# A change to a kernel

A Trainium2 kernel in Tile. Each change is traced through the code before it is run; then its result is given, and at the end why.

## The inputs

From the reference program:

~~~python
D_MODEL = 1024
BATCH = 1
SEQ = 256
DEPTH = 2
GRID_W = 64
ROPE_THETA = 10000.0
EPS = 1e-6
Q_BLOCK = 128
MLA_HEADS = 8
MLA_Q_LORA = 256
MLA_KV_LORA = 128
MLA_NOPE = 64
MLA_ROPE = 32
MLA_V = 64
MLA_QK = MLA_NOPE + MLA_ROPE
GQA_HEADS = 8
GQA_KV_HEADS = 2
GQA_HEAD_DIM = 64
POOL_WINDOWS = (2, 4, 8, 16)
POOL_GROUPS = 4
POOL_GROUP = 128
POOL_WIDTH = POOL_GROUPS * POOL_GROUP
N_BRANCH = 3
MLA_OUT = MLA_HEADS * MLA_V
GQA_OUT = GQA_HEADS * GQA_HEAD_DIM
D_FF = 2816
CONV_W = 3
IN_SIZES = (MLA_Q_LORA, MLA_KV_LORA, MLA_ROPE,
            GQA_HEADS * GQA_HEAD_DIM, GQA_KV_HEADS * GQA_HEAD_DIM, GQA_KV_HEADS * GQA_HEAD_DIM,
            POOL_WIDTH, N_BRANCH * D_MODEL)
IN_WIDTH = (MLA_Q_LORA + MLA_KV_LORA + MLA_ROPE
            + (GQA_HEADS + 2 * GQA_KV_HEADS) * GQA_HEAD_DIM
            + POOL_WIDTH + N_BRANCH * D_MODEL)
PLE_DIM = 256
HEAD_DIM = 64
DIFF_HEADS = 4
DSA_HEADS = 8
IDX_HEADS = 8
IDX_DIM = 64
TOPK_MAX = 256
N_GROUPS = 4
D_EXPERT = 256
def setup_inputs(seed=0):
    out = dict(first_inputs(seed))
    for name, value in second_inputs(seed + 1).items():
        if name != "x":
            out[name + "_2"] = value
    return out
def setup_inputs(seed=0):
    import zlib
    import numpy as np
    out = dict(_drawn_inputs(seed))
    spreads = {}
    factors = {'mla_q_norm_g': 2.944,
     'mla_q_head_g': 2.921,
     'mla_k_head_g': 2.713,
     'gqa_q_head_g': 3.018,
     'gqa_k_head_g': 2.96,
     'ffn_conv_b': 2.801,
     'diff_subln_g_2': 8.0,
     'ln1_g_2': 2.866,
     'ln1_b_2': 2.937,
     'b_route_group_2': 8.0,
     'b_route_expert_2': 8.0,
     'ln2_g_2': 3.539,
     'ln2_b_2': 3.038}
    for name, (base, spread) in spreads.items():
        noise = np.random.default_rng([zlib.crc32(name.encode()), seed]).standard_normal(out[name].shape)
        drawn = base * np.exp(spread * noise) if base else spread * noise
        out[name] = __import__('jax').numpy.asarray(drawn.astype(out[name].dtype))
    for name, factor in factors.items():
        out[name] = (out[name] * factor).astype(out[name].dtype)
    return out
~~~

## The kernel

This version passes the check below. Parts that the changes do not touch are left out, as marked.

~~~python
import math
from contextlib import ExitStack, nullcontext
import numpy as np
import concourse.bass as bass
import concourse.tile as tile
from concourse import mybir
F32 = mybir.dt.float32
F32R = mybir.dt.float32r
I32 = mybir.dt.int32
AF = mybir.ActivationFunctionType
ALU = mybir.AluOpType
AX = mybir.AxisListType
PSUM = bass.MemoryType.PSUM
P = 128
S = 256
D = 1024
DEPTH = 2
# ... lines 18 to 22 left out
CAP = 32
TOPK = 64
C_ID, C_CM, C_TRI, C_IOTA, C_THR = 0, 128, 512, 640, 672
C_CCM, C_SSM, C_CCG, C_SSG, C_INVF, C_EDGE, C_OWN = 680, 744, 808, 936, 1064, 1080, 1144
C_N = 1148
T_AN, T_FN, T_PS, T_CW, T_CB, T_QN, T_KVN, T_SUB, T_LG, T_LB = 0, 8, 16, 20, 152, 196, 198, 199, 200, 208
# ... lines 29 to 31 left out
WIDE = {"w_in": (D, 4768), "mla_w_uq": (256, 768), "mla_w_ukv": (128, 1024), "w_branch_mla": (512, D),
        "w_branch_gqa": (512, D), "w_branch_pool": (512, D), "w_out": (D, D), "ffn_w_up": (D, 2 * DFF),
        "ffn_w_down": (DFF, D), "w_in_2": (D, 5704), "w_branch_diff_2": (512, D), "w_branch_dsa_2": (512, D),
        "w_out_2": (D, D)}
BLOCKS = {n: [(0, D, 2)] for n in ("w_out", "w_out_2", "ffn_w_down")}
# ... lines 37 to 43 left out
class Merge:
# ... lines 45 to 47 left out
    def gate(self, b, cb):
        def f():
            net = self.net
            g = self.g[b, cb] = net.big([P, 4, S], name="gate")
            def done(j, ps):
                net.nc.scalar.activation(g[:, 2 * j:2 * j + 2], ps, AF.Tanh, scale=0.5)
            net.proj_feat(self.xf, self.wg, 8, self.c0 + 1024 * b + 512 * cb, done)
        return f
    def add(self, b, cb):
        def f():
# ... lines 58 to 60 left out
            first, last = b == self.order[0], b == self.order[-1]
            if first:
                self.m[cb] = net.big([P, 4, S], name="m")
            if last and self.parts is None:
                self.parts = net.new_h()
            def done(j, ps):
                g = self.g[b, cb][:, 2 * j:2 * j + 2]
                m = self.m[cb][:, 2 * j:2 * j + 2]
                if first:
                    nc.vector.scalar_tensor_tensor(m, g, 1.0, ps, op0=ALU.add, op1=ALU.mult)
                    return
                u = net.t2([P, 2, S])
                nc.vector.scalar_tensor_tensor(u, g, 1.0, ps, op0=ALU.add, op1=ALU.mult)
                nc.gpsimd.tensor_add(m, m, u)
                if last:
                    hh, ll = (p[:, 4 * cb + 2 * j:4 * cb + 2 * j + 2] for p in self.parts)
                    nc.scalar.activation(hh, m, AF.Copy, scale=0.5)
                    nc.vector.scalar_tensor_tensor(ll, m, 0.5, hh.bitcast(F32), op0=ALU.mult, op1=ALU.subtract)
            net.proj_feat(lambda k: (o[0][:, k], o[1][:, k]), w, 4, 512 * cb, done)
        return f
class Net:
    def __init__(self, ctx, tc, ins, out, ring=6, hl=4, nb4=13, dbg=None):
        self.tc, self.nc, self.i, self.out, self.dbg = tc, tc.nc, ins, out, dbg or {}
# ... lines 84 to 86 left out
        self.hl = pool("hl", hl)
        self.b4 = pool("b4", nb4)
        self.b2 = pool("b2", 10)
        self.xp = pool("xp", 1)
        self.tp = pool("tp", 2)
        self.acc = pool("acc", 4, space=PSUM)
        self.w = pool("w", 4, space=PSUM)
        self.n = 0
# ... lines 95 to 102 stand in the diff
    def big(self, shape, dt=F32, name="b"):
        return self.b4.tile(shape, dt, tag="b4", name=self.nm(name))
    def tmp(self, tag, shape, dt=F32, bufs=None):
        return self.tp.tile(shape, dt, tag=tag, name=self.nm(tag), **({"bufs": bufs} if bufs else {}))
    def small(self, shape):
        n = math.prod(shape[1:]) * 4
        assert n in (256, 512)
        return self.tmp(f"s{n}", shape, bufs={256: 7, 512: 10}[n])
    def t2(self, shape, dt=F32):
        return self.b2.tile(shape, dt, tag="b2", name=self.nm("t2"))
    def pacc(self):
        return self.acc.tile([P, 512], F32, tag="acc", name=self.nm("acc"))
    def pw(self):
        return self.w.tile([P, 512], F32, tag="w", name=self.nm("w"))
    def load_raw(self, src, shape):
        t = self.ring.tile([P, 2048], F32, tag="ring", name=self.nm("ring"))
# ... lines 119 to 121 left out
    def load(self, src):
        if self.ahead:
            want, v = self.ahead.pop(0)
            assert want == src, (want, src)
            return v
        return self.load_raw(self.block(src), src[2::2])
    def block(self, src):
        (name, l), k0, nk, c0, n = src
        rows, cols = WIDE[name]
        assert (c0, n, nk) in BLOCKS[name], (name, c0, n, nk)
        at = (l * cols + c0) * rows + k0 * P * n
        ap = self.i[name]
        return bass.AP(tensor=ap.tensor, offset=ap.offset + at, ap=[[nk * n, P], [1, nk * n]])
    def load_ahead(self, srcs):
        for src in srcs:
            self.ahead.append((src, self.load_raw(self.block(src), src[2::2])))
    def new_parts(self):
# ... lines 139 to 144 stand in the diff
        out = []
        step = -(-a // -(-a * per // 1024))
        for k in range(0, a, step):
            m = min(step, a - k)
            hv, lv = (t[:, :m * per].rearrange("p (a b) -> p a b", a=m) for t in self.new_parts())
            nc.scalar.copy(hv, v[:, k:k + m])
# ... lines 151 to 156 stand in the diff
        mm(out, a[0], b[1], start=False, stop=False)
        mm(out, a[1], b[0], start=False, stop=stop)
    def flush(self):
        todo, self.todo = self.todo, []
        for f in todo:
            f()
    def proj_tok(self, xs, w, nk, c0, n, done):
        acc = [self.pacc() for _ in range(2)]
        step = min(4, nk)
        for k0 in range(0, nk, step):
            u = self.unit((w, k0, step, c0, n))
# ... lines 168 to 173 left out
    def proj_feat(self, x, w, nk, c0, done):
        n = 2048 // nk
        for c in range(0, 512, n):
            u = self.unit((w, 0, nk, c0 + c, n))
# ... lines 178 to 182 left out
    def feat_pair(self, ps, x, u, c, cut=1):
        n = S // cut
        for t in range(cut):
            for f in range(2):
                for k in range(len(u)):
                    wt = [part[:, c + f * P:c + (f + 1) * P] for part in u[k]]
                    self.mm3(ps[:, f * S + t * n:f * S + (t + 1) * n], wt, [v[:, t * n:(t + 1) * n] for v in x(k)],
                             k == 0, k == len(u) - 1)
    def proj_full(self, xs, srcs, nu, done):
        acc = [[self.pacc() for _ in range(2)] for _ in range(2)]
# ... lines 193 to 198 left out
    def full_step(self, acc, xs, srcs, steps, nu):
        us = [self.unit(srcs(i)) for i in steps]
        for t in range(2):
            for i, u in zip(steps, us):
                for c in range(2):
                    for k in range(2):
                        wt = [part[:, c * 512:(c + 1) * 512] for part in u[k]]
                        self.mm3(acc[t][c], xs(2 * i + k, t), wt, i == 0 and k == 0, i == nu - 1 and k == 1)
    def to_parts(self, hh, ll, ps, scale=None):
        nc = self.nc
        if scale is None:
            nc.scalar.copy(hh, ps)
            nc.vector.tensor_sub(ll, ps, hh.bitcast(F32))
            return
        if not isinstance(ps, list):
            hh, ll, ps, scale = [hh], [ll], [ps], [scale]
        for h, p, s in zip(hh, ps, scale):
            nc.scalar.activation(h, p, AF.Identity, scale=s)
        for h, lo, p, s in zip(hh, ll, ps, scale):
            nc.vector.scalar_tensor_tensor(lo, p, s, h.bitcast(F32), op0=ALU.mult, op1=ALU.subtract)
    def new_h(self):
        h = self.xp.tile([P, 8, S], F32R, tag="hH", name=self.nm("hH"))
        lo = self.xp.tile([P, 8, S], F32R, tag="hL", name=self.nm("hL"))
        return h, lo
    def transpose_x(self, src, gcol=None):
        nc = self.nc
        hh, ll = self.new_h()
        for t in range(2):
            sl = slice(t * P, (t + 1) * P)
            for j in range(2):
                ps = self.pw().rearrange("p (a b) -> p a b", a=4)
                for a in range(4):
                    c = 4 * j + a
                    nc.tensor.transpose(ps[:, a], src(t)[:, c * P:(c + 1) * P], self.ident)
                if gcol is None:
                    self.to_parts(hh[:, 4 * j:4 * j + 4, sl], ll[:, 4 * j:4 * j + 4, sl], ps)
                else:
                    self.to_parts([hh[:, 4 * j + a, sl] for a in range(4)], [ll[:, 4 * j + a, sl] for a in range(4)],
                                  [ps[:, a] for a in range(4)], [gcol[:, 4 * j + a:4 * j + a + 1] for a in range(4)])
        return hh, ll
    def rms_transpose(self, gcol):
        nc = self.nc
        xn = []
        for t in range(2):
            ss = self.tmp("ss", [P, 2], bufs=2)
            rs = self.tmp("rs", [P, 1], bufs=2)
# ... lines 245 to 251 left out
            for n in range(2):
                sl = slice(n * 512, (n + 1) * 512)
# ... lines 254 to 261 left out
        self.ident = c[:, C_ID:C_ID + P]
# ... lines 263 to 275 left out
        r = self.cp.tile([P, R_N], F32, tag="rows", name=self.nm("rows"))
        self.bcast_row(r, self.i["rows"], l * R_N, R_N)
        return r
    def softmax_T(self, lq, rk, scale, mask=None):
        nc = self.nc
        ps = self.pw()
# ... lines 282 to 286 left out
        nm = self.tmp("nm", [P, 2], bufs=4)
# ... lines 288 to 293 left out
        else:
            src = self.t2([P, 512])
            for t in range(2):
                sl = slice(off[t], off[t] + nk[t])
# ... lines 298 to 300 left out
        for t in range(2):
            sl = slice(off[t], off[t] + nk[t])
# ... lines 303 to 305 left out
    def normalise(self, pr, su, causal):
# ... lines 307 to 309 left out
        for t in range(2):
            sl = (slice(0, P) if t == 0 else slice(P, P + S)) if causal else slice(t * S, t * S + S)
# ... lines 312 to 314 left out
        ps = self.pw()
# ... lines 316 to 330 left out
        nc.gpsimd.tensor_scalar(dst, src, eps, None, op0=ALU.add)
        nc.gpsimd.tensor_tensor(dst, dst, self.half[:, :dst.shape[-1]], op=ALU.pow)
    def evac(self, dst, src):
        self.nev += 1
        if self.nev % 2:
            self.nc.scalar.copy(dst, src)
        else:
            self.nc.vector.tensor_copy(dst, src)
    def pair_out(self, pts, vs, causal, hh, ll):
        nc = self.nc
        ps = self.pw()
# ... lines 342 to 353 left out
        for _, n, i in order:
            seqs[n][i]()
    def first_layer(self, l):
        nc, i = self.nc, self.i
        ft = self.ft[:, l]
        rows = self.row_params(l)
# ... lines 360 to 362 left out
        hh, ll = self.rms_transpose(ft[:, T_AN:T_AN + 8])
        xs = lambda k, t: (hh[:, k, t * P:(t + 1) * P], ll[:, k, t * P:(t + 1) * P])
        xf = lambda k: (hh[:, k], ll[:, k])
        def tables(cc, ss, n, g, gs):
            t1 = self.small([P, 2, n])
            t2 = self.small([P, 2, n])
# ... lines 369 to 380 left out
        def rope(dst, src, tab, t, nh, half, bt, add):
            t1, t2 = tab
# ... lines 383 to 388 left out
        rs = self.tmp("mrs", [P, 2, 3], bufs=1)
# ... lines 390 to 426 left out
        def gqa_q(t, ps):
# ... lines 428 to 438 left out
            def f():
                tr = self.pw()
# ... lines 441 to 444 left out
        def gqa_kv(t, ps):
# ... lines 446 to 455 left out
            def f():
                tr = self.pw()
# ... lines 458 to 467 left out
        def head_T(dst, src, t):
            def f():
                tr = self.pw()
# ... lines 471 to 518 left out
        def pool_branch():
            po.extend(self.big([P, 4, S], F32R, "po") for _ in range(2))
            pb = self.big([P, 4, 272], name="pb")
            pc = self.big([P, 3, 272], name="pc")
            add = nc.gpsimd.tensor_add
# ... lines 524 to 594 left out
    def ffn(self, l):
        nc, i = self.nc, self.i
        ft = self.ft[:, l]
        hh, ll = self.rms_transpose(ft[:, T_FN:T_FN + 8])
# ... lines 599 to 603 left out
        def up(j):
# ... lines 605 to 610 left out
            for g in range(2):
# ... lines 612 to 616 left out
                for f in range(2):
                    o, u = cv[g][:, f], ps[g][:, f * S:(f + 1) * S]
                    nc.vector.scalar_tensor_tensor(o[:, 1:], u[:, :S - 1], tap(0, f), o[:, 1:], op0=ALU.mult, op1=ALU.add)
                    nc.vector.scalar_tensor_tensor(o[:, :S - 1], u[:, 1:], tap(2, f), o[:, :S - 1], op0=ALU.mult,
                                                   op1=ALU.add)
# ... lines 622 to 625 left out
            self.mark = nc.vector.tensor_sub(a[:, 1], cv[0], a[:, 0].bitcast(F32)).ins
            parts[j] = a
        def down(*js):
            def xs(k, t):
                a = parts[k // 2]
                return a[:, 0, k % 2, t * P:(t + 1) * P], a[:, 1, k % 2, t * P:(t + 1) * P]
            self.full_step(acc, xs, lambda j: (w_dn, 2 * j, 2, 0, D), js, nb)
        for j in range(nb):
            up(j)
            if 0 < j < nb - 1:
                down(j - 1)
        down(nb - 2, nb - 1)
# ... lines 638 to 648 left out
    def rotations(self):
# ... lines 650 to 653 left out
        with self.tc.issue_after(self.mark):
            nc.vector.tensor_copy(pf, pi)
        a, k, b = (self.tmp(f"rot{n}", [P, 2, 16], bufs=1) for n in range(3))
        invf = self.c[:, None, C_INVF:C_INVF + 16].to_broadcast([P, 2, 16])
        nc.vector.tensor_mul(a, invf, pf[:, :, None].to_broadcast([P, 2, 16]))
        magic = 12582912.0
        nc.vector.tensor_scalar(k, a, 1 / (2 * math.pi), magic, op0=ALU.mult, op1=ALU.add)
        nc.vector.tensor_scalar(k, k, -magic, None, op0=ALU.add)
# ... lines 662 to 665 left out
        for cc in (c1, c2, c3):
            nc.vector.scalar_tensor_tensor(a, k, -cc, a, op0=ALU.mult, op1=ALU.add)
# ... lines 668 to 670 left out
        nc.vector.tensor_scalar(b, b, -1.0, math.pi / 2, op0=ALU.mult, op1=ALU.add)
# ... lines 672 to 676 left out
        self.gsub = self.cp.tile([P, DEPTH, 1], F32, name="gsub")
        with self.tc.issue_after(self.last_pow):
            for l in range(DEPTH):
                nc.gpsimd.tensor_scalar(self.gsub[:, l], self.ft[:, l, T_SUB:T_SUB + 1],
                                        (1.0 - self.lam_init(l)) * math.sqrt(128.0), None, op0=ALU.mult)
    def second_layer(self, l, out=None):
        nc, i = self.nc, self.i
        rows = self.row_params(l)
        c = self.c
        w_in = ("w_in_2", l)
# ... lines 687 to 693 stand in the diff
        prod = self.small([P, 2, 64])
        lam = self.tmp("lam", [P, 2], bufs=2)
        nlam = self.tmp("nlam", [P, 1], bufs=2)
        nc.gpsimd.tensor_mul(prod, lp[:, :, 0], lp[:, :, 1])
        nc.vector.reduce_sum(lam, prod, axis=AX.X)
        nc.scalar.activation(lam, lam, AF.Exp)
        nc.gpsimd.tensor_sub(nlam, lam[:, 1:2], lam[:, 0:1])
        nc.gpsimd.tensor_scalar(nlam, nlam, -lam_init, None, op0=ALU.add)
        def rope(dst, src, t, nh):
            nc.scalar.copy(dst[:, :, 16:], src[:, :, 16:])
            bc = lambda ap: ap[:, None, :].to_broadcast([P, nh, ap.shape[-1]])
            bt = self.small([P, 8, 16])[:, :nh]
# ... lines 706 to 709 left out
        iq = [self.big([P, 10, 64], name="iq") for _ in range(2)]
# ... lines 711 to 715 left out
        def idx_b(t, ps):
# ... lines 717 to 719 left out
            def f():
                tr, tk = self.pw(), self.pw()
                q = iq[t].rearrange("p h d -> p (h d)")
                for j in range(4):
                    nc.tensor.transpose(tr[:, j * P:(j + 1) * P], q[:, j * P:(j + 1) * P], self.ident)
                nc.tensor.transpose(tk[:, :P], q[:, 512:640], self.ident)
                self.evac(iqT[:, :, t * P:(t + 1) * P], v3(tr, 4))
                self.evac(ikT[:, t * P:(t + 1) * P], tk[:, :P])
            self.todo.append(f)
        mb = self.t2([P, 3 * P])
        score = self.t2([P, 3 * P])
        sls = (slice(0, P), slice(P, 3 * P))
        def idx_scores(t):
            def f():
                n = P * (t + 1)
                sc = score[:, sls[t]]
                for j in range(4):
                    b, hs = 64 * (j % 2), (2 * (j // 2), 2 * (j // 2) + 1)
                    ps = self.pw()[:, :2 * n]
                    for m, h in enumerate(hs):
                        nc.tensor.matmul(ps[:, m * n:(m + 1) * n], iqT[b:b + 64, h, t * P:(t + 1) * P],
                                         ikT[b:b + 64, :n], start=True, stop=True)
                    r = self.t2([P, 512])[:, :2 * n]
                    nc.scalar.activation(r, ps, AF.Relu)
                    for m, h in enumerate(hs):
                        nc.vector.scalar_tensor_tensor(sc, r[:, m * n:(m + 1) * n],
                                                       iw[:, t, 2 * h + j % 2:2 * h + j % 2 + 1],
                                                       cm[:, sls[t]] if j + m == 0 else sc, op0=ALU.mult, op1=ALU.add)
# ... lines 748 to 760 left out
        def heads_T(name, c0):
            dst = self.big([P, 4, S], name=name)
            def done(t, ps):
# ... lines 764 to 766 left out
                def f():
                    tr = self.pw()
# ... lines 769 to 787 left out
        def alloc(parts, name):
            return lambda: parts.extend(self.big([P, 4, S], F32R, name) for _ in range(2))
        def diff_head(h):
            def f():
# ... lines 792 to 800 left out
                for t in range(2):
                    nc.vector.scalar_tensor_tensor(pr[0][:, sls[t]], pr[1][:, sls[t]], r[:, t:t + 1], pr[0][:, sls[t]],
                                                   op0=ALU.mult, op1=ALU.add)
                pt = self.probs_T(pr[0], True)
                ps = self.pw()
# ... lines 806 to 810 left out
                rs = self.tmp("drs", [P, 2], bufs=2)
                o = self.t2([P, S])
# ... lines 813 to 815 left out
                nc.vector.scalar_tensor_tensor(rs, su[0], 128 * LN_EPS, su[0], op0=ALU.mult, op1=ALU.mult)
                nc.vector.tensor_add(ss, ss, rs)
                nc.gpsimd.tensor_tensor(rs, ss, self.half[:, :2], op=ALU.pow)
                for t in range(2):
                    nc.vector.tensor_scalar(o[:, t * P:(t + 1) * P], ps[:, t * P:(t + 1) * P], rs[:, t:t + 1], None,
                                            op0=ALU.mult)
                tr = self.pw()
                for t in range(2):
                    nc.tensor.transpose(tr[:, t * P:(t + 1) * P], o[:, t * P:(t + 1) * P], self.ident)
                self.to_parts(ya[0][:, h], ya[1][:, h], tr[:, :S], self.gsub[:, l])
# ... lines 826 to 840 left out
        self.weave([alloc(yb, "yb")] + [dsa_head(h) for h in range(8)],
                   [mg.gate(0, 1), mg.add(0, 0), mg.add(0, 1), mg.gate(1, 0), mg.gate(1, 1)])
        mg.add(1, 0)()
        mg.add(1, 1)()
        w_out = ("w_out_2", l)
        self.load_ahead([(w_out, k, 2, 0, D) for k in range(0, 8, 2)])
        self.early, self.slot = [], 0
        self.early = [self.weights(src) for src in [self.gate_embed(l)[:, 2 * n * D:2 * (n + 1) * D] for n in range(2)]
                      + [self.expert("gate", l, 0)]]
# ... lines 850 to 857 stand in the diff
            self.nc.gpsimd.memset(r, 0.0)
# ... lines 859 to 892 stand in the diff
        ft = self.ft[:, l]
        gain = lambda k: (ft[:, T_LG + k:T_LG + k + 1], ft[:, T_LB + k:T_LB + k + 1])
        wr = self.t2([P, 8, 64])
        nc.sync.dma_start(wr, i["wr"][l].rearrange("(p c) f -> p c f", p=P))
        z = [self.big([P, 8, P], name="z") for _ in range(2)]
        xr = [self.big([P, 4, S], name="xr") for _ in range(2)]
        lg, pick, m8, wk = (self.small([P, 2, 64])[:, :, :40] for _ in range(4))
# ... lines 900 to 906 left out
        pr4 = self.small([P, 2, 4, 8])
        nmx = self.tmp("rnm", [P, 2, 2], bufs=1)
        mask, place, cnt, comb = (self.small([P, 2, 32]) for _ in range(4))
        oneh = [self.big([P, 32, CAP], name="oneh") for _ in range(2)]
        for t in range(2):
            mu, rs = self.moments(t)
            xv = self.x[:, t].rearrange("q (p c) -> q c p", c=8)
            for n in range(2):
                nc.vector.tensor_scalar(z[t][:, 4 * n:4 * n + 4], xv[:, 4 * n:4 * n + 4], mu, rs, op0=ALU.subtract,
                                        op1=ALU.mult)
        turned, logits = [None, None], []
        for t in range(2):
            sl = slice(t * P, (t + 1) * P)
            for j in range(2):
                ps = self.pw()
                for a in range(4):
                    turned[t] = nc.tensor.transpose(ps[:, a * P:(a + 1) * P], z[t][:, 4 * j + a], self.ident).ins
                for a in range(4):
                    self.affine(j, xr[j][:, a, sl], ps[:, a * P:(a + 1) * P], *gain(4 * j + a))
        for t in range(2):
            sl = slice(t * P, (t + 1) * P)
            ps = self.pw()
            for k in range(8):
                nc.tensor.matmul(ps[:, :64], xr[k // 4][:, k % 4, sl], wr[:, k], start=k == 0, stop=k == 7)
            logits.append(ps)
        masked = None
        for t in range(2):
            with self.tc.issue_after(masked) if t else nullcontext():
                nc.vector.tensor_add(lg[:, t, :36], logits[t][:, :36], rows[:, R_BR:R_BR + 36])
# ... lines 936 to 944 left out
            masked = nc.vector.scalar_tensor_tensor(v3(mask[:, t], 4), v3(wk[:, t, :32], 4), -2e38,
                                                    oh[:, t, :, None].to_broadcast([P, 4, 8]), op0=ALU.is_lt,
                                                    op1=ALU.mult).ins
        for t in range(2):
            masked = nc.vector.tensor_scalar(place[:, t], mask[:, t], -1e4, 1e4, op0=ALU.mult, op1=ALU.add).ins
        for t in range(2):
            ps = self.pw()
            nc.tensor.matmul(ps[:, :32], c[:, C_TRI:C_TRI + P], mask[:, t], start=True, stop=True)
            self.counted = nc.tensor.matmul(ps[:, 32:64], self.ones, mask[:, t], start=True, stop=True).ins
            if t:
                nc.vector.tensor_add(place[:, 1], place[:, 1], cnt[:, 0])
            with self.tc.issue_after(masked):
                nc.vector.tensor_add(place[:, t], place[:, t], ps[:, :32])
            nc.vector.tensor_copy(cnt[:, t], ps[:, 32:64])
            placed = self.one_hot(oneh[t], place[:, t], 0, 4)
        with self.tc.issue_after(placed):
            for t in range(2):
                placed = self.one_hot(oneh[t], place[:, t], 4, 32)
        ohb = oh[:, :, :, None].to_broadcast([P, 2, 4, 8])
        nc.vector.tensor_mul(pr4, le, ohb)
        nc.vector.reduce_sum(el, pr4.rearrange("p t g e -> p t e g"), axis=AX.X)
        nc.vector.reduce_sum(sel, mask.rearrange("p t (g e) -> p t e g", g=4), axis=AX.X)
        nc.vector.reduce_max(nmx[:, 1], el, axis=AX.X)
# ... lines 968 to 973 left out
        nc.vector.reduce_sum(den, w2, axis=AX.X)
        nc.vector.tensor_mul(den, den, sm)
        nc.vector.reciprocal(den, den)
        nc.gpsimd.tensor_mul(w2, w2, den[:, :, None].to_broadcast([P, 2, 8]))
        for t in range(2):
            nc.gpsimd.tensor_mul(v3(comb[:, t], 4), oh[:, t, :, None].to_broadcast([P, 4, 8]),
                                 w2[:, t, None, :].to_broadcast([P, 4, 8]))
        nc.gpsimd.tensor_add(cnt[:, 0], cnt[:, 0], cnt[:, 1])
        mx = self.tmp("emx", [P, 1], bufs=1)
        nc.vector.reduce_max(mx, cnt[:, 0], axis=AX.X)
        over = self.tmp("over", [P, 7], bufs=1)
        nc.vector.tensor_scalar(over, c[:, C_THR:C_THR + 7], mx, None, op0=ALU.is_lt)
        nc.vector.reduce_sum(mx, over, axis=AX.X)
        more = self.tmp("more", [P, 1], I32, bufs=1)
        nc.vector.tensor_copy(more, mx)
        def keep(after):
            for h in range(2):
                with self.tc.issue_after(after):
                    g1, b1 = (self.spread(l, 0, r, h) for r in range(2))
                for t in range(2):
                    x = self.x[:, t, h * 512:(h + 1) * 512]
                    zv = z[t].rearrange("q c p -> q p c")[:, 64 * h:64 * h + 64]
# ... lines 996 to 1002 stand in the diff
                nc.vector.tensor_scalar(place, place, -float(CAP), None, op0=ALU.add)
                again = [self.big([P, 32, CAP], name="oneh") for _ in range(2)]
# ... lines 1005 to 1010 stand in the diff
        else:
            self.last_affine = self.nc.vector.tensor_scalar(dst, src, scale, offset, op0=ALU.mult, op1=ALU.add).ins
    def one_hot(self, out, place, a=0, b=32):
# ... lines 1014 to 1020 stand in the diff
        self.slot += 1
        if n < 2:
            parts = [self.big([P, D], name="we") for _ in range(2)]
        elif n == 2:
            parts = [self.t2([P, 512]) for _ in range(4)]
        elif n < 3 + self.n_ring:
            parts = [self.ring.tile([P, 2 * D], F32, tag="ring", name=self.nm("we"))]
        elif n < 3 + self.n_ring + self.n_hl:
# ... lines 1029 to 1039 stand in the diff
            self.nc.sync.dma_start(t, src[:, j * n:(j + 1) * n])
            out += [t[:, q:q + 512] for q in range(0, n, 512)]
        return out
    def expert(self, w, l, e):
        return self.i[f"w_exp_{w}_2"][l, e // 8, e % 8].rearrange("(p c) f -> p (c f)", p=P)
    def gate_embed(self, l):
        return self.i["w_ple_gate_2"][l].rearrange("(p c) f -> p (c f)", p=P)
    def expert_pass(self, l, z, oneh, comb, gain, weights, main=None):
        nc = self.nc
        mm = nc.tensor.matmul
# ... lines 1050 to 1055 stand in the diff
                ps = self.pw()
                ks = range(per * j, per * j + per)
                for a, k in enumerate(ks):
                    for t in range(2):
                        mm(ps[:, a * n:(a + 1) * n], z[t][:, k], flat(oneh[t])[:, pair * S + lo:pair * S + lo + n],
                           start=t == 0, stop=t == 1)
                for a, k in enumerate(ks):
                    self.affine(j, xg[k // 4][:, k % 4, lo:lo + n], ps[:, a * n:(a + 1) * n], *gain(k))
        xg = pair_tiles()
        gather(xg, 0, 0, P)
        if main:
# ... lines 1067 to 1086 stand in the diff
            if g == 0:
                gather(xg, 0, P, P)
            elif g % 2 and g < 7:
                xg = pair_tiles()
                gather(xg, g // 2 + 1, 0, S)
            sil = self.t2([P, S])
            hid = self.t2([P, 2, P])
            nc.scalar.activation(sil, ps[:, :S], AF.Silu)
            nc.vector.tensor_mul(hid, sil.rearrange("s (p c) -> s c p", c=2),
                                 ps[:, S:].rearrange("s (p c) -> s c p", c=2))
            if main and g == 0:
                keep(last)
# ... lines 1099 to 1149 stand in the diff
            if main and g < 4:
                embed.send(last)
            elif main and g == 6:
                next(embed)
    def embed(self, l, xr, turned):
        nc, i = self.nc, self.i
        src = self.gate_embed(l)
        acc = {(t, h): self.pacc() for t in range(2) for h in range(2)}
        def step(t, n, lhs, w, a, last, hs=(0, 1)):
            for h in hs:
                m = nc.tensor.matmul(acc[t, h], lhs[:, t * P:(t + 1) * P], w[2 * a + h], start=n == 0, stop=n == last)
            return m.ins
        w = [self.weights(src[:, 2 * n * D:2 * (n + 1) * D]) for n in range(2)]
        x0 = lambda t, k, hs=(0, 1): step(t, k, xr[0][:, k], w[k // 2], k % 2, 7, hs)
        with self.tc.issue_after(turned):
            x0(0, 0)
            x0(0, 1, (0,))
        with self.tc.issue_after(self.counted):
            x0(0, 1, (1,))
        after = yield
        for t, ks in ((0, (2, 3)), (1, range(4))):
            with self.tc.issue_after(after):
# ... lines 1172 to 1174 left out
        sl = lambda h: slice(h * 512, (h + 1) * 512)
        pT = self.t2([P, 2, S])
        nc.sync.dma_start(pT, i["pT"][l].rearrange("(p c) t -> p c t", p=P))
        w = self.weights(i["w_ple_2"][l].rearrange("(p c) f -> p (c f)", p=P))
        pe = [self.big([P, D], name="pe") for _ in range(2)]
        for t in range(2):
            for h in range(2):
                ps = self.pw()
                for k in range(2):
                    nc.tensor.matmul(ps, pT[:, k, t * P:(t + 1) * P], w[2 * k + h], start=k == 0, stop=k == 1)
                self.evac(pe[t][:, sl(h)], ps)
        yield
        for n in range(2, 4):
            w = self.weights(src[:, 2 * n * D:2 * (n + 1) * D])
            after = (yield) if n == 3 else None
            with self.tc.issue_after(after) if n == 3 else nullcontext():
                for k in range(2 * n, 2 * n + 2):
                    for t in range(2):
                        last = step(t, k, xr[1][:, k % 4], w, k % 2, 7)
            if n == 2:
                yield
        for h in range(2):
            for t in range(2):
                v, x = self.t2([P, 512]), self.x[:, t, sl(h)]
                nc.scalar.activation(v, acc[t, h], AF.Tanh, scale=0.5)
                nc.vector.scalar_tensor_tensor(v, v, 1.0, pe[t][:, sl(h)], op0=ALU.add, op1=ALU.mult)
                nc.vector.scalar_tensor_tensor(x, v, 0.5, x, op0=ALU.mult, op1=ALU.add)
        yield last
# ... lines 1203 to 1232 left out
def _blocks(name, w):
    rows, cols = WIDE[name]
# ... lines 1235 to 1262 left out
def program(tc, ins, out, dbg=None):
# ... lines 1264 to 1272 left out
def kernel(**inputs):
# ... lines 1274 to 1277 left out
    ins = {n: nc.dram_tensor(f"in_{n}", a.shape, mybir.dt.from_np(a.dtype), kind="ExternalInput").ap()
# ... lines 1279 to 1284 left out
~~~

## The check

Each version is built for the chip and then run in the instruction-level simulator with its race detector on. The run must end, and the outputs must be finite and agree with the reference within bounds. A version can fail by a data race, a semaphore race, a deadlock, NaN or inf, wrong values, a read of memory that it has not written, or a refusal by the build. The simulator fills memory that was never written with NaN and refuses most reads of bytes that still belong to an earlier tile. Tile gives a tile its slot at its first write; tiles of one tag take their slots in the order in which the code first writes them, while other ready work may be reordered; a deadlock over slots is found when the kernel is built.

## Change 1, to the kernel above

~~~diff
--- before.py
+++ after.py
@@ -95,8 +95,9 @@
         self.nev = 0
         self.pts = {}
         self.n_ring, self.n_hl = ring, hl
-        self.ahead = []
+        self.ahead, self.cut = [], []
         self.todo = []
+        self.turned = None
     def nm(self, s):
         self.n += 1
         return f"{s}_{self.n}"
@@ -139,6 +140,10 @@
         t = self.hl.tile([P, 2, 1024], F32R, tag="HL", name=self.nm("HL"))
         return t[:, 0], t[:, 1]
     def unit(self, src):
+        if self.cut:
+            want, u = self.cut.pop(0)
+            assert want == src, (want, src)
+            return u
         nc = self.nc
         v = self.load(src)
         a, per = src[2], src[4]
@@ -151,6 +156,8 @@
             nc.vector.tensor_sub(lv, v[:, k:k + m], hv.bitcast(F32))
             out += [(hv[:, j], lv[:, j]) for j in range(m)]
         return out
+    def cut_ahead(self, n):
+        self.cut = [(src, self.unit(src)) for src in [src for src, _ in self.ahead[:n]]]
     def mm3(self, out, a, b, start, stop):
         mm = self.nc.tensor.matmul
         mm(out, a[0], b[0], start=start, stop=False)
@@ -687,7 +694,8 @@
         lam_init = self.lam_init(l)
         cm = c[:, C_CM:C_CM + 3 * P]
         v3 = lambda ap, a: ap.rearrange("p (a b) -> p a b", a=a)
-        hh, ll = self.transpose_x(lambda t: self.x[:, t])
+        hh, ll = self.turned or self.transpose_x(lambda t: self.x[:, t])
+        self.turned = None
         xs = lambda k, t: (hh[:, k, t * P:(t + 1) * P], ll[:, k, t * P:(t + 1) * P])
         xf = lambda k: (hh[:, k], ll[:, k])
         lp = rows[:, R_LAM:R_LAM + 256].rearrange("p (a b d) -> p a b d", a=2, b=2)
@@ -850,8 +858,7 @@
         self.residual(*mg.parts, w_out, ALPHA)
         self.dump("sr", l, self.x)
         nxt = [(("w_in_2", l + 1), k0, 4, c0, n) for c0, n in ((3072, 320), (3392, 264), (0, 512)) for k0 in (0, 4)][:5]
-        self.experts(l, rows, lambda: self.load_ahead(nxt) if l + 1 < DEPTH else None)
-        self.layer_norm(l, out)
+        self.experts(l, rows, nxt if l + 1 < DEPTH else [], out)
     def norm_rows(self):
         r = self.ln_rows = self.cp.tile([P, 512], F32, name="ln_rows")
         with self.tc.issue_after(self.last_pow):
@@ -859,34 +866,57 @@
         for j, n in enumerate(("ln1_g", "ln1_b", "ln2_g", "ln2_b")):
             n_rows = 2 * DEPTH
             self.nc.sync.dma_start(r[j * n_rows:(j + 1) * n_rows], self.i[f"{n}_2"].rearrange("l (a n) -> (l a) n", a=2))
+    def norm_row(self, l, norm, which, h):
+        r = (2 * norm + which) * 2 * DEPTH + 2 * l + h
+        return self.ident[:, r:r + 1].to_broadcast([P, P])
     def spread(self, l, norm, which, h, ps=None):
         ps = self.pw() if ps is None else ps
-        r = (2 * norm + which) * 2 * DEPTH + 2 * l + h
-        self.nc.tensor.matmul(ps, self.ident[:, r:r + 1].to_broadcast([P, P]), self.ln_rows, start=True, stop=True)
+        self.nc.tensor.matmul(ps, self.norm_row(l, norm, which, h), self.ln_rows, start=True, stop=True)
         return ps
-    def moments(self, t):
+    def moments(self, t, keep=None):
         nc = self.nc
-        st = self.tmp("st", [P, 2, 6], bufs=2)
-        mv = self.tmp("mv", [P, 2], bufs=2)
-        rs = self.tmp("lrs", [P, 1], bufs=2)
+        st, mv, rs = keep or self.moment_tiles()
         for n in range(2):
             nc.vector.bn_stats(st[:, n], self.x[:, t, n * 512:(n + 1) * 512])
         nc.vector.bn_aggr(mv, st.rearrange("p a b -> p (a b)"))
         self.rsqrt(rs, mv[:, 1:2], LN_EPS)
         return mv[:, 0:1], rs
-    def layer_norm(self, l, out=None):
+    def moment_tiles(self):
+        return [self.tmp(n, s, bufs=2) for n, s in (("st", [P, 2, 6]), ("mv", [P, 2]), ("lrs", [P, 1]))]
+    def layer_norm(self, l, stats, out):
         nc = self.nc
-        gb = self.gb
-        for t in range(2):
-            mu, rs = self.moments(t)
+        mu, rs = zip(*((mv[:, 0:1], rs) for _, mv, rs in stats))
+        halves = [(t, h, self.x[:, t, h * 512:(h + 1) * 512]) for t in range(2) for h in range(2)]
+        def centre(t, h, x):
+            nc.vector.scalar_tensor_tensor(x, x, mu[t], self.gb[h], op0=ALU.subtract, op1=ALU.mult)
+        def scale(t, h, x):
+            return nc.vector.scalar_tensor_tensor(x, x, rs[t], self.gb[2 + h], op0=ALU.mult, op1=ALU.add).ins
+        if out is not None:
+            for t, h, x in halves:
+                centre(t, h, x)
+                scale(t, h, x)
+                nc.sync.dma_start(out[0, t * P:(t + 1) * P, h * 512:(h + 1) * 512], x)
+            return
+        diag = [self.small([P, P]) for _ in range(2)]
+        for t in range(2):
+            nc.vector.tensor_scalar(diag[t], self.ident, rs[t], None, op0=ALU.mult)
             for h in range(2):
-                sl = slice(h * 512, (h + 1) * 512)
-                x = self.x[:, t, sl]
-                nc.vector.scalar_tensor_tensor(x, x, mu, gb[h], op0=ALU.subtract, op1=ALU.mult)
-                nc.vector.scalar_tensor_tensor(x, x, rs, gb[2 + h], op0=ALU.mult, op1=ALU.add)
-                if out is not None:
-                    nc.sync.dma_start(out[0, t * P:(t + 1) * P, sl], x)
-    def experts(self, l, rows, ahead):
+                centre(*halves[2 * t + h])
+        hh, ll = self.new_h()
+        for t in range(2):
+            sl = slice(t * P, (t + 1) * P)
+            for j in range(2):
+                ps = self.pw().rearrange("p (a b) -> p a b", a=4)
+                for a in range(4):
+                    nc.tensor.matmul(ps[:, a], self.ln_rows[:, a * P:(a + 1) * P],
+                                     self.norm_row(l, 1, 1, j), start=True, stop=False)
+                    nc.tensor.matmul(ps[:, a], self.x[:, t, (4 * j + a) * P:(4 * j + a + 1) * P], diag[t], start=False,
+                                     stop=True)
+                self.to_parts(hh[:, 4 * j:4 * j + 4, sl], ll[:, 4 * j:4 * j + 4, sl], ps)
+        self.turned = hh, ll
+        for t, h, x in halves:
+            scale(t, h, x)
+    def experts(self, l, rows, ahead, out):
         nc, i = self.nc, self.i
         c = self.c
         v3 = lambda ap, a: ap.rearrange("p (a b) -> p a b", a=a)
@@ -996,7 +1026,11 @@
                     nc.vector.scalar_tensor_tensor(v3(x, 64), zv, ALPHA, v3(g1, 64), op0=ALU.mult, op1=ALU.mult)
                     nc.vector.scalar_tensor_tensor(x, b1, ALPHA, x, op0=ALU.mult, op1=ALU.add)
         self.expert_pass(l, z, oneh, comb, gain, self.weights, (keep, self.embed(l, xr, turned[0])))
-        ahead()
+        self.load_ahead(ahead)
+        stats = [self.moment_tiles() for _ in range(2)]
+        for t in range(2):
+            self.moments(t, stats[t])
+        self.cut_ahead(len(ahead[:2]))
         n = nc.values_load(more[0:1, 0:1], min_val=0, max_val=7)
         with self.tc.If(n > 0):
             with self.tc.For_i(0, n, 1):
@@ -1005,6 +1039,9 @@
                 for t in range(2):
                     self.one_hot(again[t], place[:, t])
                 self.expert_pass(l, z, again, comb, gain, self.spare)
+            for t in range(2):
+                self.moments(t, stats[t])
+        self.layer_norm(l, stats, out)
     def affine(self, j, dst, src, scale, offset):
         if j % 2 == 0:
             self.nc.scalar.activation(dst, src, AF.Identity, scale=scale, bias=offset)
@@ -1014,7 +1051,7 @@
         n = b - a
         return self.nc.vector.tensor_tensor(out[:, a:b], self.c[:, None, C_IOTA:C_IOTA + CAP].to_broadcast([P, n, CAP]),
                                             place[:, a:b, None].to_broadcast([P, n, CAP]), op=ALU.is_equal).ins
-    def weights(self, src, bare=False):
+    def weights(self, src):
         if self.early:
             return self.early.pop(0)
         n = self.slot if self.slot < 3 else (self.slot - 3) % (self.n_ring + self.n_hl + 2) + 3
@@ -1029,11 +1066,13 @@
             parts = [self.hl.tile([P, 2 * D], F32, tag="HL", name=self.nm("we"))]
         else:
             parts = [self.xp.tile([P, 2 * D], F32, tag=("hH", "hL")[n - 3 - self.n_ring - self.n_hl], name=self.nm("we"))]
-        if bare:
+        if src is None:
             return parts[0], [parts[0][:, q:q + 512] for q in range(0, 2 * D, 512)]
         return self.quarters(parts, src)
-    def spare(self, src, bare=False):
-        return self.quarters([self.hl.tile([P, 2 * D], F32, tag="HL", name=self.nm("we"))], src)
+    def spare(self, src):
+        self.slot += 1
+        tag = ("hH", "hL")[self.slot % 2]
+        return self.quarters([self.xp.tile([P, 2 * D], F32, tag=tag, name=self.nm("we"))], src)
     def quarters(self, parts, src):
         out, n = [], 2 * D // len(parts)
         for j, t in enumerate(parts):
@@ -1050,6 +1089,7 @@
         flat = lambda ap: ap.rearrange("p a b -> p (a b)")
         pair_tiles = lambda: [self.big([P, 4, S], name="xg") for _ in range(2)]
         keep, embed = main or (None, None)
+        sets = [range(4)] if main else [(0, 1), (2, 3)]
         def gather(xg, pair, lo, n):
             per = 512 // n
             for j in range(8 // per):
@@ -1067,20 +1107,33 @@
             next(embed)
         for g in range(8):
             final = main and g == 7
+            tr = self.pw()
+            for t in range(2):
+                nc.tensor.transpose(tr[:, t * P:(t + 1) * P], flat(oneh[t])[:, g * P:(g + 1) * P], self.ident)
+            for t in range(2):
+                mm(tr[:, S:S + 4], flat(oneh[t])[:, g * P:(g + 1) * P], comb[:, t, 4 * g:4 * g + 4], start=t == 0,
+                   stop=t == 1)
+            at = self.t2([P, S])
+            own = self.tmp("own", [P, 4], bufs=2)
+            sw = self.tmp("sw", [P, 1], bufs=2)
+            nc.vector.tensor_copy(at, tr[:, :S])
+            nc.vector.tensor_mul(own, tr[:, S:S + 4], self.c[:, C_OWN:C_OWN + 4])
+            nc.vector.reduce_sum(sw, own, axis=AX.X)
             ps = self.pw()
             h0 = (g % 2) * P
             last = None
             for m, w in enumerate(("gate", "up")):
                 if final and m:
                     last = embed.send(last)
-                wt = [weights(self.expert(w, l, 4 * g + e)) for e in range(4)]
-                for k in range(8):
-                    for e in range(4):
-                        with self.tc.issue_after(last) if final and m and k + e == 0 else nullcontext():
-                            last = mm(ps[32 * e:32 * e + 32, m * S:(m + 1) * S],
-                                      xg[k // 4][:, k % 4, h0 + 32 * e:h0 + 32 * e + 32],
-                                      wt[e][k // 2][:, k % 2 * S:(k % 2 + 1) * S], start=k == 0, stop=k == 7,
-                                      tile_position=(0, 32 * e)).ins
+                for es in sets:
+                    wt = {e: weights(self.expert(w, l, 4 * g + e)) for e in es}
+                    for k in range(8):
+                        for e in es:
+                            with self.tc.issue_after(last) if final and m and k + e == 0 else nullcontext():
+                                last = mm(ps[32 * e:32 * e + 32, m * S:(m + 1) * S],
+                                          xg[k // 4][:, k % 4, h0 + 32 * e:h0 + 32 * e + 32],
+                                          wt[e][k // 2][:, k % 2 * S:(k % 2 + 1) * S], start=k == 0, stop=k == 7,
+                                          tile_position=(0, 32 * e)).ins
             if final:
                 with self.tc.issue_after(last):
                     self.gb = [self.spread(l, 1, r // 2, r % 2, self.pacc()) for r in range(4)]
@@ -1099,51 +1152,44 @@
             tr = self.pw()
             for j in range(2):
                 nc.tensor.transpose(tr[:, j * P:(j + 1) * P], hid[:, j], self.ident)
-            for t in range(2):
-                nc.tensor.transpose(tr[:, S + t * P:S + (t + 1) * P], flat(oneh[t])[:, g * P:(g + 1) * P], self.ident)
-            hs = self.t2([P, 512])
-            self.evac(hs, tr)
-            ps = self.pw()
-            for t in range(2):
-                mm(ps[:, :4], flat(oneh[t])[:, g * P:(g + 1) * P], comb[:, t, 4 * g:4 * g + 4], start=t == 0, stop=t == 1)
-            own = self.tmp("own", [P, 4], bufs=2)
-            sw = self.tmp("sw", [P, 1], bufs=2)
-            nc.vector.tensor_mul(own, ps[:, :4], self.c[:, C_OWN:C_OWN + 4])
-            nc.vector.reduce_sum(sw, own, axis=AX.X)
-            wd = [weights(self.expert("down", l, 4 * g + e), final) for e in range(4)]
-            if final:
-                for n in range(2):
-                    for e, (v, _) in enumerate(wd):
-                        src = self.expert("down", l, 4 * g + e).rearrange("p (c f) -> p c f", c=2)
-                        nc.sync.dma_start(v.rearrange("p (c f) -> p c f", c=2)[:, :, n * 512:(n + 1) * 512],
-                                          src[:, :, n * 512:(n + 1) * 512])
-                wd = [q for _, q in wd]
+            hs = self.t2([P, S])
+            self.evac(hs, tr[:, :S])
             y = self.big([P, D], name="y")
-            def down(n):
-                pd = self.pw()
+            pd = [self.pw() for _ in range(2)]
+            def down(n, wd):
                 sl = slice(n * 512, (n + 1) * 512)
                 for j in range(2):
-                    for e in range(4):
-                        mm(pd[32 * e:32 * e + 32], hs[:, j * P + 32 * e:j * P + 32 * e + 32], wd[e][2 * j + n],
+                    for e, v in wd.items():
+                        mm(pd[n][32 * e:32 * e + 32], hs[:, j * P + 32 * e:j * P + 32 * e + 32], v[2 * j + n],
                            start=j == 0, stop=j == 1, tile_position=(0, 32 * e))
+                if 3 not in wd:
+                    return
                 if n == 0:
-                    nc.scalar.activation(y[:, sl], pd, AF.Identity, scale=sw)
+                    nc.scalar.activation(y[:, sl], pd[n], AF.Identity, scale=sw)
                 else:
-                    nc.vector.tensor_scalar(y[:, sl], pd, sw, None, op0=ALU.mult)
+                    nc.vector.tensor_scalar(y[:, sl], pd[n], sw, None, op0=ALU.mult)
             def scatter(t, n):
                 sl = slice(n * 512, (n + 1) * 512)
                 pb = self.pw()
-                mm(pb, hs[:, S + t * P:S + (t + 1) * P], y[:, sl], start=True, stop=True)
+                mm(pb, at[:, t * P:(t + 1) * P], y[:, sl], start=True, stop=True)
                 nc.vector.tensor_add(self.x[:, t, sl], self.x[:, t, sl], pb)
-            down(0)
             if final:
-                for t in range(2):
-                    scatter(t, 0)
-                down(1)
-                for t in range(2):
-                    scatter(t, 1)
+                wd = {e: weights(None) for e in range(4)}
+                for n in range(2):
+                    for e, (v, _) in wd.items():
+                        v, src = (a.rearrange("p (c f) -> p c f", c=2)[:, :, n * 512:(n + 1) * 512]
+                                  for a in (v, self.expert("down", l, 4 * g + e)))
+                        nc.sync.dma_start(v, src)
+                wd = {e: q for e, (_, q) in wd.items()}
+                for n in range(2):
+                    down(n, wd)
+                    for t in range(2):
+                        scatter(t, n)
             else:
-                down(1)
+                for es in sets:
+                    wd = {e: weights(self.expert("down", l, 4 * g + e)) for e in es}
+                    for n in range(2):
+                        down(n, wd)
                 for t in range(2):
                     for n in range(2):
                         scatter(t, n)
~~~

### Trace

1. The hunks in order:
   - `__init__`: new `self.cut` and `self.turned`.
   - `unit` pops from `cut`; `cut_ahead` fills it with HL tiles from ring loads.
   - `second_layer` takes hh/ll from `self.turned` when it is set; `experts` now gets the list `nxt` and `out`.
   - `norm_row` is split out of `spread`; `moments` may take given tiles; `moment_tiles` uses tags st, mv, lrs.
   - `layer_norm` is rewritten: diag in s512, matmuls into tag w, tiles from `new_h`.
   - `experts`: load ahead, moments, cut, then the `If`, moments again inside it, then `layer_norm`.
   - `weights(None)` replaces `bare`; `spare` moves from HL to hH/hL.
   - `expert_pass`: one-hot transposes and the `comb` product move to the head of each g; weights come in `sets`; `pd` becomes two banks; `at` and `hs` are split.

2. `cut_ahead`. The inner list copies the sources out of `self.ahead[:n]`. While the outer list is built `self.cut` is still `[]`, so `unit` passes its new branch and `load` pops the ahead entry with the same source. The first two entries are (3072, 320) with k0 = 0 and 4. `proj_tok` asks for k0 = 0, 4 with step 4 through the same `unit`, in the order in which `ahead` was consumed before. With an empty list, `len(ahead[:2])` is 0 and `cut` stays empty. Names and order agree.

3. HL count. For a = 4, per = 320: `-a * per // 1024` is -2, so the step is 2 and each unit takes 2 HL tiles. Two units hold 4, which is the whole default pool. Are four present? The removed `spare` took four HL tiles together for one `wt` list, so the passing code needed at least four. Those four stay held across the `If`. Would anything need a fifth before they are released? In the loop `spare` now uses only hH/hL. The next `unit` that asks for HL is the third, after the projection that uses the cut parts. That projection needs hh/ll and `pacc`, neither of which waits on HL. The suspected slot cycle does not form.

4. `spare` on xp with one buffer per tag. `sets` is `[(0, 1), (2, 3)]`. `self.slot` rises by one per call, so e = 0 and e = 1 take opposite tags, whatever the starting parity. The 8 matmul steps over both finish, then e = 2, 3 reuse the tags. Each tile is 2048 fp32, 8 KiB, like `[P, 8, S]`. The down sets follow the same rule, and 96 calls per pass keep parity. No set holds three tiles. `layer_norm`'s `new_h` is first written after the loop's tiles in code order.

5. PSUM groups under split sets. In `ps`, experts 0 and 1 write quadrants 0 and 1, columns 0-255, then 2 and 3 write the other quadrants; up follows in columns 256-511. The Trainium skill's PSUM page says a start clears the bank only on the quadrants written, so each quadrant's gate sums are complete before up starts there. In `pd[n]`, set (0, 1) runs j = 0, 1 for n = 0, then n = 1; set (2, 3) fills quadrants 2 and 3. `if 3 not in wd: return` delays evacuation to the second set, and with `range(4)` it evacuates at once. No half bank is read.

6. Head of g. `tr[:, :S]` gets two finished transposes, then `tr[:, S:S + 4]` runs start at t = 0 and stop at t = 1. The start clears bits, not data, so the transposes survive. VectorE reads only written columns. `comb` is produced on GpSimd before `expert_pass`, and nothing that produces it waits for g = 0's matmuls. `at` is read by the scatters of the same g; `own`, `sw` keep two buffers.

7. Slots of tag w, four of them. A middle trip: tr, ps, two or four gather banks, tr, pd[0], pd[1], four pb. Each earlier bank has an evacuation that depends on no later one, except `pd[0]` in the overflow pass, which must be held together with `pd[1]`; the four slots allow that. In the final trip, first writes run pd[0], pb, pb, pd[1], pb, pb, because a slot comes at the first write. For b2, a trip takes at, sil, hid, hs, plus embed's tiles, out of ten. No wait is circular.

8. Final trip weights. `weights(None)`: `early` has been emptied by three pops, and the slot number is past 2, so `parts` has one tile. The generator over `(v, self.expert(...))` evaluates that tuple before rebinding `v`. Quarter `2 * j + n` starts at column 1024j + 512n, which is c = j, half n of the DMA. Both halves are written before use.

9. Moments. `stats` tiles are written before the `If` from x after the last scatter, and rewritten inside it after the loop, when x has changed. If n is 0 the first values stand; otherwise the second do. Either way `layer_norm` reads the value for the final x.

10. Arithmetic of `layer_norm`. `centre` gives (x - mu) * gain, `scale` multiplies by rs and adds the bias, as before. The transposed form: lhsT is x[tok, feat], rhs is diag[tok, tok], so the output is [feat, tok] = x * rs[tok]. The bias matmul with lhsT `ln_rows[:, a * P:...]` and the broadcast identity column gives `ln_rows[r, a * 128 + feat]` for every token; r = 12 + 2l + j is the ln2_b half j, rows 12 to 15 of the 16 loaded. Feature (4j + a) * 128 matches. Operands are fp32, all 128 partitions. `diag` is 512 bytes per partition, legal for `small`; `x` is overwritten by `scale` after the matmuls read it, an order Tile tracks.

11. The four accumulation pairs share one bank. Could the bias matmul of a = 1, which needs no x, be issued before the x matmul of a = 0? Then its start would clear the bits and the bias of a = 0 would be lost. Writes of one engine to one bank are kept in queue order by Tile, and `gather` has the same shape: pairs per bank whose t = 1 operand arrives later than t = 0. So the pairs stay closed one by one, and each later start meets a finished group.

12. `self.turned`. hh/ll are written before `second_layer(l + 1)` takes and clears them; the last layer goes by `out` and returns early. `gb` occupies four acc banks, the two gains until the last `centre` and the two biases until `scale`; the next layer's `pacc` waits for VectorE only.

13. Weighing. No step ends in a fault. The riskiest new access is the start=False x matmul on a bank that later starts also clear, closed by same-bank queue order. Next is the full HL pool held across the `If`, closed by `spare` on hH/hL. The zero-step moving operand is a legal free-dimension step as far as the printed lines show; the Trainium skill does not say otherwise. The forecast is that the version passes.

Verdict before the run: it passes the check (chance of passing: 82 in 100).

### Result

The version passed the check.

## Why change 1 passed

A near version deadlocked:

~~~text
DeadlockException: Deadlock detected!
Tile we_1923_12602 (needed by I-12603, InstDMACopy from kernel.py::1079) is waiting for a slot of tag 'hH' of pool 'xp' (bufs=1); all of that tag's slots are held by we_1921_12598.
Tile we_1924_12604 (needed by I-12605, InstDMACopy from kernel.py::1079) is waiting for a slot of tag 'hL' of pool 'xp' (bufs=1); all of that tag's slots are held by we_1922_12600.
If the tiles on a line above must be live at the same time, raise bufs= for their tag or give some of them another tag.
  line 1323, in kernel: with tile.TileContext(nc) as tc:
~~~

From that version to this one (the hunks that bear on the fault; 2 others are left out):

~~~diff
--- before.py
+++ after.py
@@ -1090,4 +1090,5 @@
         pair_tiles = lambda: [self.big([P, 4, S], name="xg") for _ in range(2)]
         keep, embed = main or (None, None)
+        sets = [range(4)] if main else [(0, 1), (2, 3)]
         def gather(xg, pair, lo, n):
             per = 512 // n
@@ -1125,12 +1126,13 @@
                 if final and m:
                     last = embed.send(last)
-                wt = [weights(self.expert(w, l, 4 * g + e)) for e in range(4)]
-                for k in range(8):
-                    for e in range(4):
-                        with self.tc.issue_after(last) if final and m and k + e == 0 else nullcontext():
-                            last = mm(ps[32 * e:32 * e + 32, m * S:(m + 1) * S],
-                                      xg[k // 4][:, k % 4, h0 + 32 * e:h0 + 32 * e + 32],
-                                      wt[e][k // 2][:, k % 2 * S:(k % 2 + 1) * S], start=k == 0, stop=k == 7,
-                                      tile_position=(0, 32 * e)).ins
+                for es in sets:
+                    wt = {e: weights(self.expert(w, l, 4 * g + e)) for e in es}
+                    for k in range(8):
+                        for e in es:
+                            with self.tc.issue_after(last) if final and m and k + e == 0 else nullcontext():
+                                last = mm(ps[32 * e:32 * e + 32, m * S:(m + 1) * S],
+                                          xg[k // 4][:, k % 4, h0 + 32 * e:h0 + 32 * e + 32],
+                                          wt[e][k // 2][:, k % 2 * S:(k % 2 + 1) * S], start=k == 0, stop=k == 7,
+                                          tile_position=(0, 32 * e)).ins
             if final:
                 with self.tc.issue_after(last):
@@ -1153,24 +1155,18 @@
             hs = self.t2([P, S])
             self.evac(hs, tr[:, :S])
-            wd = [weights(self.expert("down", l, 4 * g + e), final) for e in range(4)]
-            if final:
-                for n in range(2):
-                    for e, (v, _) in enumerate(wd):
-                        src = self.expert("down", l, 4 * g + e).rearrange("p (c f) -> p c f", c=2)
-                        nc.sync.dma_start(v.rearrange("p (c f) -> p c f", c=2)[:, :, n * 512:(n + 1) * 512],
-                                          src[:, :, n * 512:(n + 1) * 512])
-                wd = [q for _, q in wd]
             y = self.big([P, D], name="y")
-            def down(n):
-                pd = self.pw()
+            pd = [self.pw() for _ in range(2)]
+            def down(n, wd):
                 sl = slice(n * 512, (n + 1) * 512)
                 for j in range(2):
-                    for e in range(4):
-                        mm(pd[32 * e:32 * e + 32], hs[:, j * P + 32 * e:j * P + 32 * e + 32], wd[e][2 * j + n],
+                    for e, v in wd.items():
+                        mm(pd[n][32 * e:32 * e + 32], hs[:, j * P + 32 * e:j * P + 32 * e + 32], v[2 * j + n],
                            start=j == 0, stop=j == 1, tile_position=(0, 32 * e))
+                if 3 not in wd:
+                    return
                 if n == 0:
-                    nc.scalar.activation(y[:, sl], pd, AF.Identity, scale=sw)
+                    nc.scalar.activation(y[:, sl], pd[n], AF.Identity, scale=sw)
                 else:
-                    nc.vector.tensor_scalar(y[:, sl], pd, sw, None, op0=ALU.mult)
+                    nc.vector.tensor_scalar(y[:, sl], pd[n], sw, None, op0=ALU.mult)
             def scatter(t, n):
                 sl = slice(n * 512, (n + 1) * 512)
@@ -1178,13 +1174,21 @@
                 mm(pb, at[:, t * P:(t + 1) * P], y[:, sl], start=True, stop=True)
                 nc.vector.tensor_add(self.x[:, t, sl], self.x[:, t, sl], pb)
-            down(0)
             if final:
-                for t in range(2):
-                    scatter(t, 0)
-                down(1)
-                for t in range(2):
-                    scatter(t, 1)
+                wd = {e: weights(None) for e in range(4)}
+                for n in range(2):
+                    for e, (v, _) in wd.items():
+                        v, src = (a.rearrange("p (c f) -> p c f", c=2)[:, :, n * 512:(n + 1) * 512]
+                                  for a in (v, self.expert("down", l, 4 * g + e)))
+                        nc.sync.dma_start(v, src)
+                wd = {e: q for e, (_, q) in wd.items()}
+                for n in range(2):
+                    down(n, wd)
+                    for t in range(2):
+                        scatter(t, n)
             else:
-                down(1)
+                for es in sets:
+                    wd = {e: weights(self.expert("down", l, 4 * g + e)) for e in es}
+                    for n in range(2):
+                        down(n, wd)
                 for t in range(2):
                     for n in range(2):
~~~

The place where this could most easily have broken is the overflow pass, where `spare` draws from pool `xp`, tags `hH` and `hL`. The message gives `bufs=1` for `hH` and `hL`, so two weight tiles can be live at once.

The line that keeps it right is `sets = [range(4)] if main else [(0, 1), (2, 3)]`. With `for es in sets:`, the overflow pass loads experts 0 and 1, runs their 8 steps of k, and only then loads 2 and 3 into the released slots. `down(n, wd)` does the same for the down weights; `pd = [self.pw() for _ in range(2)]` holds both banks open across the two sets, and `if 3 not in wd:` delays evacuation until all four quadrants are written.

The near version already had the alternating tag in `spare`, but built `wt = [weights(self.expert(w, l, 4 * g + e)) for e in range(4)]`. The first matmuls at k = 0 span all four experts, and experts 0 and 1 are read until k = 7. The message fits: we_1923 waits for `hH` held by we_1921, and we_1924 for `hL` held by we_1922. These are likely the third and fourth weights of one group. The count, one slot each for `hH` and `hL`, comes from the message and the code; here each weight tile holds its slot until its last reader.

The trace in hindsight. The forecast was right. Step 4 decided it: "No set holds three tiles", with one buffer per tag and alternating tags, is what the near version's message confirms.

Step 9 holds: the code places the second `moments` after the `For_i` loop and within the `If`, as the step states. Recounted: 3 weights times 4 experts times 8 groups is 96 calls, even.

Step 7 miscounts the banks of a trip: `gather` takes two at g = 0, four at g = 1, 3 and 5, and none at g = 2, 4 and 6, and the list leaves out the banks that `keep` and `embed` take from tag w in the main pass. Step 3 rested on the default `hl=4`, backed by the four HL tiles that the removed `spare` held together, since no printed line shows the call of `Net`; step 11 leaned on Tile keeping same-bank writes in queue order. The pass settles the slot doubts of steps 3, 4 and 7 for the build; for the chip it settles nothing.

To carry over. When weight tiles move to tags with one buffer each, count how many must be live together in the interleaved matmul loop, and check that the loop is split so that no set exceeds the slots.
